# A change to a kernel

A Trainium2 kernel in raw Bass. Each change is traced through the code before it is run; then its result is given, and at the end why.

## The inputs

From the reference program:

~~~python
D_MODEL = 1024
BATCH = 1
SEQ = 2048
DEPTH = 1
DEC_BATCH = 8
DEC_SEQ = 1
PAST_LEN = 16384
PAGE_SIZE = 128
HEAD_DIM = 128
RET_HEADS = 4
RET_W = RET_HEADS * HEAD_DIM
MLA_HEADS = 4
MLA_NOPE = 128
MLA_ROPE = 64
MLA_V = 128
MLA_W = MLA_HEADS * MLA_V
Q_LORA = 384
KV_LORA = 256
MEM_HEADS = 4
MEM_W = MEM_HEADS * HEAD_DIM
N_MEM = 256
D_MIX = RET_W + MLA_W + MEM_W
RET_CHUNK = 128
Q_BLOCK = 128
ROPE_BASE = 10000.0
EPS = 1e-6
MLA_SCALE = (MLA_NOPE + MLA_ROPE) ** -0.5
MEM_SCALE = HEAD_DIM ** -0.5
IN_SIZES = (RET_W, RET_W, RET_W, Q_LORA, KV_LORA, MLA_ROPE, MEM_W, D_MIX)
D_IN = RET_W * 3 + Q_LORA + KV_LORA + MLA_ROPE + MEM_W + D_MIX
kernel_name = 'hybrid_retention_mla_memory_step'
_drawn_inputs = setup_inputs
def setup_inputs(seed: int = 0) -> dict:
    key = jax.random.key(seed)
    ks = jax.random.split(key, 24)
    f32 = jnp.float32
    N_PAGES = PAST_LEN // PAGE_SIZE
    n_used = DEC_BATCH * N_PAGES
    N_PHYS = n_used + n_used // 4
    nrm = lambda k, shape, scale: jax.random.normal(k, shape, f32) * scale
    gain = lambda k, shape: 1.0 + 0.02 * jax.random.normal(k, shape, f32)
    perm = jax.random.permutation(ks[6], N_PHYS)
    page_table = perm[:n_used].reshape(DEC_BATCH, N_PAGES).astype(jnp.int32)
    return {
        'x_prompt': nrm(ks[0], (BATCH, SEQ, D_MODEL), 1.0),
        'x_sample': nrm(ks[1], (DEC_BATCH, DEC_SEQ, D_MODEL), 1.0),
        'mem_prompt': nrm(ks[2], (BATCH, N_MEM, D_MODEL), 1.0),
        'cache_ckv': nrm(ks[3], (DEPTH, N_PHYS, PAGE_SIZE, KV_LORA), 1.0),
        'cache_kpe': nrm(ks[4], (DEPTH, N_PHYS, PAGE_SIZE, MLA_ROPE), 1.0),
        'page_table': page_table,
        'state_ret': nrm(ks[5], (DEPTH, DEC_BATCH, RET_HEADS, HEAD_DIM, HEAD_DIM), 0.1),
        'cache_mem_k': nrm(ks[7], (DEPTH, DEC_BATCH, N_MEM, MEM_HEADS, HEAD_DIM), 1.0),
        'cache_mem_v': nrm(ks[8], (DEPTH, DEC_BATCH, N_MEM, MEM_HEADS, HEAD_DIM), 1.0),
        'norm_g': gain(ks[9], (DEPTH, D_MODEL)),
        'w_in': nrm(ks[10], (DEPTH, D_MODEL, D_IN), D_MODEL ** -0.5),
        'ret_gn_g': gain(ks[11], (DEPTH, RET_W)),
        'mla_qnorm_g': gain(ks[12], (DEPTH, Q_LORA)),
        'w_uq': nrm(ks[13], (DEPTH, Q_LORA, MLA_HEADS, MLA_NOPE + MLA_ROPE), Q_LORA ** -0.5),
        'w_uk': nrm(ks[14], (DEPTH, KV_LORA, MLA_HEADS, MLA_NOPE), KV_LORA ** -0.5),
        'mla_kvnorm_g': gain(ks[15], (DEPTH, KV_LORA)),
        'w_uv': nrm(ks[16], (DEPTH, KV_LORA, MLA_HEADS, MLA_V), KV_LORA ** -0.5),
        'mem_norm_g': gain(ks[17], (DEPTH, D_MODEL)),
        'w_mem_kv': nrm(ks[18], (DEPTH, D_MODEL, 2 * MEM_W), D_MODEL ** -0.5),
        'w_out': nrm(ks[19], (DEPTH, D_MIX, D_MODEL), D_MIX ** -0.5),
        'final_norm_g': gain(ks[20], (D_MODEL,)),
    }
def setup_inputs(seed=0):
    import zlib
    import numpy as np
    out = dict(_drawn_inputs(seed))
    spreads = {}
    factors = {'cache_ckv': 8.0,
     'cache_kpe': 8.0,
     'ret_gn_g': 71.991,
     'mla_qnorm_g': 8.0,
     'mla_kvnorm_g': 8.994,
     'mem_norm_g': 23.714,
     'final_norm_g': 25.174,
     'cache_mem_k': 7.934,
     'cache_mem_v': 6.682}
    for name, (base, spread) in spreads.items():
        noise = np.random.default_rng([zlib.crc32(name.encode()), seed]).standard_normal(out[name].shape)
        drawn = base * np.exp(spread * noise) if base else spread * noise
        out[name] = __import__('jax').numpy.asarray(drawn.astype(out[name].dtype))
    for name, factor in factors.items():
        out[name] = (out[name] * factor).astype(out[name].dtype)
    return out
~~~

## The kernel

This version passes the check below. Parts that the changes do not touch are left out, as marked.

~~~python
from contextlib import ExitStack
import numpy as np
import concourse.bass as bass
from concourse import mybir
F32 = mybir.dt.float32
F32R = mybir.dt.float32r
I32 = mybir.dt.int32
ALU = mybir.AluOpType
ACT = mybir.ActivationFunctionType
AX_X = mybir.AxisListType.X
RMAX = bass.bass_isa.ReduceOp.max
P = 128
D = 1024
# ... lines 14 to 20 left out
QL = 384
KVL = 256
NMEM = 256
MIX = 3 * HEADS * HD
W3 = HEADS * HD
# ... lines 26 to 29 left out
BLOCKS = SEQ // P
# ... lines 31 to 40 left out
class Room:
    def __init__(self, nc, ctx, tag):
        self.nc, self.ctx, self.tag, self.sems = nc, ctx, tag, []
        ctx.callback(self.clear)
    def sb(self, name, shape, dt=F32):
        return self.ctx.enter_context(self.nc.sbuf_tensor(f"{self.tag}_{name}", shape, dt))
    def ps(self, name, shape, dt=F32):
        return self.ctx.enter_context(self.nc.psum_tensor(f"{self.tag}_{name}", shape, dt))
    def sem(self, name):
        self.sems.append(self.nc.alloc_semaphore(f"{self.tag}_{name}"))
        return self.sems[-1]
# ... lines 52 to 108 left out
def project(nc, t):
    with ExitStack() as ctx:
# ... lines 111 to 121 left out
        kv = stage[:, :, :, :].rearrange("p b x n -> p b (x n)")
        with ExitStack() as early:
            def first(name, shape, dt=F32):
                return early.enter_context(nc.sbuf_tensor(f"pn_{name}", shape, dt))
# ... lines 126 to 129 left out
            ident = first("ident", [P, P])
# ... lines 131 to 150 left out
        st_out = [r.sem(f"st_out{j}") for j in range(2)]
# ... lines 152 to 163 left out
        with nc.Block() as block:
# ... lines 165 to 271 left out
            def _(act):
# ... lines 273 to 293 left out
                def split(s):
                    w = STRIPES[s][2]
                    act.wait_ge(w_in[s % 2], 16 * (MEM_STRIPES // 2 + s // 2 + 1))
                    if s == 1:
                        act.wait_ge(xn_ok, SAMPLE + 1)
                        act.wait_ge(kT_out, 16)
                    if s >= 2:
                        act.wait_ge(mm_ok, first_tile[s - 1])
                    act.copy(wh[s % 2][:, :, 0:w], raw[:, s % 2, :, 0:w]).then_inc(w_hi, 1)
# ... lines 303 to 349 left out
            def _(dve):
# ... lines 351 to 379 left out
                def split(s):
                    w = STRIPES[s][2]
                    dve.wait_ge(w_hi, s + 1)
                    dve.tensor_tensor(wl[s % 2][:, :, 0:w], raw[:, s % 2, :, 0:w], wh[s % 2][:, :, 0:w], ALU.subtract).then_inc(w_lo, 1)
                def rotate(n):
# ... lines 385 to 395 left out
                    for a in range(2):
                        last = dve.tensor_tensor(by_sin[:, :, a * half:(a + 1) * half], z[:, :, 1 - a, :],
# ... lines 398 to 456 left out
            def _(pe):
                def turn(b):
# ... lines 459 to 509 left out
                def sample_rows(s, u):
# ... lines 511 to 522 left out
                    if u == rows_at(s)[1]:
                        pe.wait_ge(row4_ok, s + 1)
                        if s >= 1:
                            pe.wait_ge(row_ok, s)
                        pe.matmul(ps_row[:, 0:w], parts[:, :], rows4[:, 0:w], start=True, stop=True).then_inc(row_ps, 1)
                pe.wait_ge(consts, 16)
# ... lines 529 to 539 left out
                pe.wait_ge(w_lo, 1)
                for u in range(BLOCKS):
# ... lines 542 to 545 left out
                    elif u == BLOCKS // 2 + 2:
                        turn(SAMPLE)
                    sample_rows(0, u)
                for s in range(1, len(STRIPES)):
                    pe.wait_ge(w_lo, s + 1)
# ... lines 551 to 555 left out
        self.sem = sem
# ... lines 557 to 561 left out
BATCHES = BLOCKS // BATCH4
WIDE = BATCH4 * P
STAGES = 7
BANKS = 8
# ... lines 566 to 575 stand in the diff
            if i + 1 < BATCHES and 0 <= m - TURN_AFTER < len(TURNS_OF):
                tiles.append(("turn", i + 1, TURNS_OF[m - TURN_AFTER]))
    act, dve, at = Count(), Count(), Count(-1)
    free, high, low, stage = [], [], [], []
    for what, i, k in tiles:
        if k == "kp":
            high.append(act.up())
            low.append(None)
            free.append(("act", act.at))
            stage.append(None)
        elif what == "turn":
            high.append(act.up())
            low.append(dve.up())
            free.append(("dve", dve.at))
            stage.append(None)
        elif k in ("pe0", "pe1"):
            high.append(None)
            low.append(None)
            free.append(("dve", dve.up()))
            stage.append(None)
        elif k in ("pe0s", "pe1s"):
            free.append(("dve", dve.up()))
            high.append(act.up())
            low.append(dve.up())
            stage.append(at.up())
        else:
            high.append(act.up())
            low.append(dve.up())
            free.append(("dve", dve.at))
            stage.append(at.up())
    return tiles, free, high, low, stage
class Begin:
    def __init__(self, nc, ctx, early):
        def sb(to, name, shape, dt=F32R):
            return to.enter_context(nc.sbuf_tensor(f"begin_{name}", shape, dt))
        self.ident = sb(ctx, "ident", [P, P], F32)
# ... lines 612 to 617 stand in the diff
        zc = r.sb("zc", [P, 2, BATCH4, QL + KVL + ROPE])
# ... lines 619 to 625 stand in the diff
        w_k = r.sb("w_k", [P, 2, 2, W3], F32R)
        w_v = r.sb("w_v", [P, 2, 2, W3], F32R)
        gains = r.sb("gains", [P, QL + KVL])
        ident = begin.ident
        square = r.sb("square", [P, QL], mybir.dt.bfloat16)
        square_kv = r.sb("square_kv", [P, KVL], mybir.dt.bfloat16)
        total = r.sb("total", [P, 2, 2, BATCH4])
        stat = r.sb("stat", [P, 3, 2, BATCH4])
# ... lines 634 to 638 left out
        k_parts = r.sb("k_parts", [P, BATCH4, 2, ROPE], F32R)
        xT = r.sb("xT", [P, 2, 2, 5, WIDE], F32R)
        kpT = r.sb("kpT", [P, 2, WIDE], F32R)
        by_cos = r.sb("by_cos", [P, WIDE])
        by_sin = r.sb("by_sin", [P, WIDE])
# ... lines 644 to 661 stand in the diff
            return int(k[-1]) + (3 if k[0:3] == "ckv" else 0)
        with nc.Block() as block:
            @block.sync
            def _(sp):
                first = t["s_zn"][0:WIDE, O_CQ:NAT].rearrange("(x p) n -> p x n", p=P)
                sp.dma_start(zc[:, 0, :, QL:], first[:, :, QL:]).then_inc(zk_in, 16)
# ... lines 668 to 674 stand in the diff
                sp.dma_start(raw_q[:, :, :, :].rearrange("p c h d -> p c (h d)"),
                             t["w_uq"].rearrange("a (c p) h d -> p (a c) (h d)", p=P)).then_inc(q_in, 16)
                for g, (what, i, k) in enumerate(tiles):
                    cols = slice(i * WIDE, (i + 1) * WIDE)
                    if k == "kp":
                        sp.wait_ge(act_ok, high[g])
                        sp.dma_start(t["s_kp"][:, cols], kpT[:, i % 2, :].bitcast(F32)).then_inc(kp_out, 16)
# ... lines 682 to 685 left out
                    of = st[:, o % STAGES, :, :].bitcast(F32)
                    sp.wait_ge(dve_ok, low[g])
                    if k[0] == "v":
                        x = i * BATCH4 + int(k[1])
                        to = t["s_v"][:, :, :, x * HD:(x + 1) * HD].rearrange("h p a d -> p a h d")
                        for a in range(2):
                            sp.dma_start(to[:, a, :, :], of[:, a, :].rearrange("p (h d) -> p h d", h=HEADS)).then_inc(st_out[o % STAGES], 16)
                    elif k[0] == "p":
# ... lines 694 to 702 stand in the diff
                    rows = slice(i * WIDE, (i + 1) * WIDE)
                    pool.dma_start(zc[:, i % 2, :, :], t["s_zn"][rows, O_CQ:NAT].rearrange("(x p) n -> p x n", p=P)).then_inc(z_in[i], 16)
                    pool.dma_start(rot[:, i % 2, :, :], t["c_rot"][rows, 2 * HD:].rearrange("(x p) n -> p x n", p=P)).then_inc(z_in[i], 16)
                def load_turned(i):
                    if i >= 2:
                        pool.wait_ge(dve_ok, free[index["prod", i - 2, "pe1s"]][1])
                    pool.dma_start(rotT[:, i % 2, :, :], t["c_rotT"][:, :, i * WIDE:(i + 1) * WIDE]).then_inc(rot_in[i % 2], 16)
                pool.wait_ge(k_in, 16)
# ... lines 711 to 713 left out
                for i in range(BATCHES):
                    pool.wait_ge(normed, i + 1)
                    rows = slice(i * WIDE, (i + 1) * WIDE)
# ... lines 717 to 720 left out
                    if i + 2 < BATCHES:
                        load(i + 2)
                        load_turned(i + 2)
                    if i == 2:
                        for k in ("k0", "q0", "pe0s"):
                            o = stage[index["prod", 0, k]]
                            pool.wait_ge(st_out[o % STAGES], landed(o))
                        pool.wait_ge(kp_out, 16)
                        pool.dma_start(begin.keys[:, :, :], t["s_k"][0, :, :, 0:WIDE]).then_inc(begin.arrived, 16)
                        pool.dma_start(begin.query[:, :, :], t["s_qn"][0, :, :, 0:WIDE]).then_inc(begin.arrived, 16)
                        for half in range(2):
# ... lines 732 to 737 stand in the diff
            @block.scalar
            def _(act):
                def squares(i, n):
                    act.wait_ge(z_in[i], 32 if i else 16)
                    if i >= 2:
                        act.wait_ge(normed, i - 1)
                    x, w = (slice(0, QL), QL) if n < BATCH4 else (slice(QL, QL + KVL), KVL)
                    act.wait_ge(sq_ok, squared(i) + n)
                    act.activation(square[:, 0:w], zc[:, i % 2, n % BATCH4, x], ACT.Square,
                                   accum_out=total[:, i % 2, n // BATCH4, n % BATCH4:n % BATCH4 + 1]).then_inc(sq_ok, 1)
                def high_part(g):
# ... lines 749 to 751 left out
                    if stage[g] is not None and stage[g] >= STAGES:
                        act.wait_ge(st_out[stage[g] % STAGES], landed(stage[g] - STAGES))
                    if k in ("pe0s", "pe1s"):
                        act.wait_ge(r_ok, 2 * i + int(k[2]) + 1)
                        act.copy(st[:, stage[g] % STAGES, 0, :], turned[:, :]).then_inc(act_ok, 1)
                        return
                    act.wait_ge(mm_ok, g + 1)
                    if k == "kp":
                        if i >= 2:
                            act.wait_ge(kp_out, 16 * (i - 1))
                        act.copy(kpT[:, i % 2, :], ps[:, g % BANKS, :]).then_inc(act_ok, 1)
                    elif what == "turn":
                        if i >= 2:
                            act.wait_ge(mm_ok, index["prod", i - 2, "pe1s"] + 1)
                        act.copy(xT[:, i % 2, 0, part(k), :], ps[:, g % BANKS, :]).then_inc(act_ok, 1)
                    else:
                        act.copy(st[:, stage[g] % STAGES, 0, :], ps[:, g % BANKS, :]).then_inc(act_ok, 1)
# ... lines 769 to 775 stand in the diff
                    high_part(g)
                    if what == "prod" and i + 1 < BATCHES and k in ("k0", "k1"):
                        for n in range(BATCH4):
                            squares(i + 1, BATCH4 * int(k[1]) + n)
                    if i == 0 and k == "cq2":
                        act.wait_ge(q_in, 16)
                        act.copy(w_n[:, 0, :, :, :], raw_q[:, :, :, 0:HD]).then_inc(w_hi, 1)
                    if what == "prod" and i == 0 and k == "v1":
                        act.copy(w_p[:, 0, 0, :, :, :], raw_q[:, :, :, HD:])
                        for n, here, there in halves:
                            last = act.copy(w_p[:, 0, 1, :, :, here], raw_q[:, :, :, HD + there.start:HD + there.stop])
                        last.then_inc(w_hi, 1)
            @block.vector
            def _(dve):
                link = linker(dve, chain)
                def root(i):
                    dve.wait_ge(sq_ok, squared(i + 1))
# ... lines 793 to 797 left out
                def first_root(a):
                    if a == 0:
                        dve.wait_ge(sq_ok, squared(1))
                    link(dve.tensor_scalar(stat[:, 0, a, :], total[:, 0, a, :], 1.0 / (KVL if a else QL), EPS, ALU.mult, ALU.add))
                    inverse_root(dve, link, stat[:, 0, a, :], stat[:, 1, a, :], stat[:, 2, a, :])
                def norm(i, n):
                    j = i % 2
                    if n == 0:
                        if i >= 1:
                            dve.wait_ge(mm_ok, index["turn", i - 1, "cq2"] + 1)
                        if i >= 2:
                            dve.wait_ge(new_out[j], 32 * (i // 2))
                        dve.wait_ge(gk_in, 16)
                        for x in range(BATCH4):
                            last = dve.scalar_tensor_tensor(ckvn[:, j, x, :], zc[:, j, x, QL:QL + KVL], stat[:, 1, 1, x:x + 1],
                                                            gains[:, QL:], ALU.mult, ALU.mult)
                        last.then_inc(ckv_ok, 1)
                    elif n == 1:
                        kp, half = zc[:, j, :, QL + KVL:], ROPE // 2
                        dve.wait_ge(rot0_in, 16)
# ... lines 818 to 822 left out
                        dve.tensor_tensor(k_parts[:, :, 1, :], kpe[:, j, :, :], k_parts[:, :, 0, :], ALU.subtract).then_inc(kp_ok, 1)
                    else:
                        dve.wait_ge(gq_in, 16)
                        for x in range((n - 2) * 2, (n - 1) * 2):
                            last = dve.scalar_tensor_tensor(cqn[:, x, :], zc[:, j, x, 0:QL], stat[:, 1, 0, x:x + 1], gains[:, 0:QL],
                                                            ALU.mult, ALU.mult)
                        if n == 3:
                            last.then_inc(normed, 1)
# ... lines 831 to 837 stand in the diff
                        dve.tensor_tensor(w_n[:, 1, :, :, :], raw_q[:, :, :, 0:HD], w_n[:, 0, :, :, :], ALU.subtract).then_inc(w_lo, 1)
                    else:
                        dve.tensor_tensor(w_p[:, 1, 0, :, :, :], raw_q[:, :, :, HD:], w_p[:, 0, 0, :, :, :], ALU.subtract)
                        for _, here, there in halves:
                            last = dve.tensor_tensor(w_p[:, 1, 1, :, :, here], raw_q[:, :, :, HD + there.start:HD + there.stop],
                                                     w_p[:, 0, 1, :, :, here], ALU.subtract)
                        last.then_inc(w_lo, 1)
                def low_part(g):
# ... lines 846 to 849 left out
                    if k in ("pe0", "pe1"):
                        dve.wait_ge(mm_ok, g + 1)
                        dve.wait_ge(rot_in[i % 2], 16 * (i // 2 + 1))
                        dve.tensor_tensor(by_cos[:, :], bank, rotT[:, i % 2, 0, :], ALU.mult).then_inc(dve_ok, 1)
                        return
                    if k in ("pe0s", "pe1s"):
                        dve.wait_ge(mm_ok, g + 1)
                        dve.tensor_tensor(by_sin[:, :], bank, rotT[:, i % 2, 1, :], ALU.mult).then_inc(dve_ok, 1)
                        dve.wait_ge(dve_ok, free[g][1])
                        dve.tensor_tensor(turned[:, :], by_cos[:, :], by_sin[:, :], ALU.add).then_inc(r_ok, 1)
                        dve.wait_ge(act_ok, high[g])
                        o = stage[g] % STAGES
                        dve.tensor_tensor(st[:, o, 1, :], turned[:, :], st[:, o, 0, :], ALU.subtract).then_inc(dve_ok, 1)
                        return
                    dve.wait_ge(act_ok, high[g])
                    if what == "turn":
                        dve.tensor_tensor(xT[:, i % 2, 1, part(k), :], bank, xT[:, i % 2, 0, part(k), :], ALU.subtract).then_inc(dve_ok, 1)
                    else:
                        o = stage[g] % STAGES
                        dve.tensor_tensor(st[:, o, 1, :], bank, st[:, o, 0, :], ALU.subtract).then_inc(dve_ok, 1)
                dve.wait_ge(zk_in, 16)
                for x in range(BATCH4):
                    kv = zc[:, 0, x, QL:QL + KVL]
# ... lines 873 to 891 left out
            def _(pe):
                THREE = ((0, 0), (1, 0), (0, 1))
                def turn(g):
                    _, i, k = tiles[g]
                    if k == "ckv0":
                        pe.wait_ge(ident_in, 16)
                        pe.wait_ge(ckv_ok, i + 1)
                    if k == "kp":
                        pe.wait_ge(kp_ok, i + 1)
                    if k == "cq0":
                        pe.wait_ge(normed, i + 1)
                    for x in range(BATCH4):
# ... lines 904 to 909 left out
                        mm = pe.transpose(ps[:, g % BANKS, x * P:(x + 1) * P], of, ident[:, :])
                    mm.then_inc(mm_ok, 1)
                def product(g):
                    _, i, k = tiles[g]
                    j = i % 2
                    if k == "k0":
                        pe.wait_ge(dve_ok, low[index["turn", i, "ckv1"]])
# ... lines 917 to 924 stand in the diff
                    out = ps[:, g % BANKS, :]
                    n = int(k[2 if k[0] == "p" else 1])
                    head = slice(n * P, (n + 1) * P)
                    chunks = range(2) if k[0] in "kv" else range(3)
                    steps = [(c, a, b) for c in chunks for a, b in THREE]
                    for c, a, b in steps:
                        first, last = (c, a, b) == steps[0], (c, a, b) == steps[-1]
                        if k[0] == "k":
                            mm = pe.matmul(out, w_k[:, a, c, head], xT[:, j, b, 3 + c, :], start=first, stop=last)
# ... lines 934 to 940 left out
                    mm.then_inc(mm_ok, 1)
                for g, (what, i, k) in enumerate(tiles):
                    if g >= BANKS:
                        who, count = free[g - BANKS]
                        pe.wait_ge(act_ok if who == "act" else dve_ok, count)
# ... lines 946 to 955 left out
class Ahead:
    def __init__(self, nc, ctx):
        def sb(name, shape, dt=F32R):
            return ctx.enter_context(nc.sbuf_tensor(f"ahead_{name}", shape, dt))
        self.raw = [sb(f"raw{c}", [P, 2, D], F32) for c in range(3)]
        self.wh, self.wl = [sb(n, [P, 2, D]) for n in ("wh", "wl")]
        self.cat, self.gate = [sb(n, [P, JC, P], F32) for n in ("cat", "gate")]
        self.ch, self.cl = [sb(n, [P, JC, P]) for n in ("ch", "cl")]
        self.w_in = [nc.alloc_semaphore(f"ahead_w_in{c}") for c in range(3)]
        self.gate_in, self.cat_in, self.w_hi, self.w_ok, self.silu_ok, self.gated_ok, self.hi_ok, self.lo_ok = [
            nc.alloc_semaphore(f"ahead_{n}") for n in "gate_in cat_in w_hi w_ok silu_ok gated_ok hi_ok lo_ok".split()]
        self.sems = self.w_in + [self.gate_in, self.cat_in, self.w_hi, self.w_ok, self.silu_ok, self.gated_ok, self.hi_ok, self.lo_ok]
JC = MIX // P
AHEAD_COLS = 5 * 2 * D + 4 * MIX
# ... lines 970 to 976 stand in the diff
                              for n, of in (("keys", begin.keys), ("query", begin.query), ("q_rot", begin.q_rot))]
        value = [[of_head("value", 0, j) for j in range(BATCHES)]]
        early.close()
        ahead = Ahead(nc, last)
        assert AHEAD_COLS == 4 * 2 * SEQ
        for name, of in (("keys", keys), ("query", query), ("q_rot", q_rot), ("value", value)):
# ... lines 983 to 989 stand in the diff
        ph = r.sb("ph", [P, RING, 2 * PAIR], F32R)
        pl = r.sb("pl", [P, RING, 2 * PAIR], F32R)
        cat = r.sb("cat", [P, 2, PAIR])
# ... lines 993 to 1000 stand in the diff
        cat_out = [r.sem(f"cat_out{j}") for j in range(2)]
        units = [(h, p) for h in range(HEADS) for p in range(PAIRS_Q)]
        def chunks(u, q):
# ... lines 1004 to 1006 left out
        for u in range(len(units)):
            mid = first_chunk[u][0] + len(chunks(u, 0))
            first_chunk[u][1] = mid
            first_chunk.append([mid + len(chunks(u, 1)), 0])
            first_group.append(first_group[-1] + units[u][1] + 1)
        steps = [(u, g) for u, (_, p) in enumerate(units) for g in range(0, p + 1, 2)]
# ... lines 1013 to 1026 left out
        def order():
# ... lines 1028 to 1031 left out
            yield ("turn",) + steps[0]
            for k, (u, g) in enumerate(steps):
# ... lines 1034 to 1038 left out
                if k + 1 < len(steps):
                    yield ("turn",) + steps[k + 1]
# ... lines 1041 to 1044 left out
                    yield ("cat", u, 0)
        LAST = (HEADS - 1) * PAIRS_Q
        w_rows = t["w_out"].rearrange("a (j p) n -> p (a j) n", p=P)
        gate0 = ahead.gate[:, :, :]
# ... lines 1049 to 1055 stand in the diff
                                 cat[:, u % 2, :].rearrange("p (x q) -> p x q", x=2)).then_inc(cat_out[u % 2], 16)
                    if u == LAST:
                        sp.wait_ge(pv_ps, first_group[LAST])
                        for c in range(3):
                            sp.dma_start(ahead.raw[c][:, :, :], w_rows[:, 2 * c:2 * c + 2, :]).then_inc(ahead.w_in[c], 16)
                        sp.dma_start(gate0, t["s_zt"][W3:, 0:P].rearrange("(j p) q -> p j q", p=P)).then_inc(ahead.gate_in, 16)
                    if u == LAST + 1:
                        sp.wait_ge(cat_out[LAST % 2], 16 * (LAST // 2 + 1))
                        sp.dma_start(ahead.cat[:, :, :].rearrange("p j q -> p (j q)"), t["s_cat"][0, :, :]).then_inc(ahead.cat_in, 16)
# ... lines 1065 to 1067 left out
            def _(pool):
                for h in range(HEADS):
                    b = h % 2
                    if h >= 2:
                        pool.wait_ge(pv_ps, first_group[(h - 1) * PAIRS_Q])
# ... lines 1073 to 1078 stand in the diff
                            for half in range(2):
                                pool.dma_start(q_rot[b][j][half * ROPE:(half + 1) * ROPE, :, :],
                                               t["s_qp"][h * ROPE:(h + 1) * ROPE, :, cols]).then_inc(sem, 16)
                        if h == 0 and j >= 1:
                            pool.dma_start(kpT[j][:, :], t["s_kp"][:, cols]).then_inc(kp_in[j], 16)
                        pool.dma_start(value[b][j][:, :, :], t["s_v"][h, :, :, cols]).then_inc(v_in[b][j], 16)
            @block.vector
            def _(dve):
                link = linker(dve, chain)
                def score(u, q, n):
                    s, at = u % ROWS, first_chunk[u][q]
                    if u >= ROWS and (q, n) == (0, 0):
                        dve.wait_ge(pT_ps, first_group[u - ROWS + 1])
                    c, w = chunks(u, q)[n]
                    dve.wait_ge(s_ps, at + n + 1)
                    m = causal[:, 8 * P - w * P:] if n == len(chunks(u, q)) - 1 else causal[:, 0:w * P]
                    dve.tensor_tensor_reduce(out=row[:, s, q, c * P:(c + w) * P], in0=ps_s[:, (at + n) % 3, 0:w * P],
                                             in1=m, scale=1.0, scalar=-3.0e38, op0=ALU.add, op1=ALU.max,
                                             accum_out=chunk_max[:, s, q, n:n + 1]).then_inc(s_ok, 1)
                def bias(u, q):
                    s, n = u % ROWS, len(chunks(u, q))
                    dve.wait_ge(s_ok, first_chunk[u][q] + n)
                    link(dve.reduce_max(soft[:, s, q, 0:1], chunk_max[:, s, q, 0:n], AX_X))
                    dve.tensor_scalar(soft[:, s, q, 1:2], soft[:, s, q, 0:1], -MLA_SCALE, None, ALU.mult).then_inc(bias_ok, 1)
                def normalise(u, q):
                    s = u % ROWS
                    n = (2 * units[u][1] + q + 1) * P
                    dve.wait_ge(exp_ok, 2 * u + q + 1)
                    link(dve.reciprocal(soft[:, s, q, 3:4], soft[:, s, q, 2:3]))
                    dve.tensor_scalar(row[:, s, q, 0:n], row[:, s, q, 0:n], soft[:, s, q, 3:4], None, ALU.mult).then_inc(row_ok, 1)
                def low_part(u, g):
                    n = first_group[u] + g
# ... lines 1111 to 1117 stand in the diff
                    elif what == "exp":
                        bias(u, n)
                    elif what == "norm":
                        normalise(u, n)
                        if (u, n) == (len(units) - 4, 1):
                            dve.wait_ge(ahead.w_hi, 1)
                            dve.tensor_tensor(ahead.wl[:, :, :], ahead.raw[0][:, :, :], ahead.wh[:, :, :], ALU.subtract)\
                               .then_inc(ahead.w_ok, 1)
                        elif (u, n) == (len(units) - 1, 1):
                            dve.wait_ge(ahead.cat_in, 16)
                            dve.wait_ge(ahead.silu_ok, 1)
                            dve.tensor_tensor(ahead.cat[:, :, :], ahead.cat[:, :, :], gate0, ALU.mult).then_inc(ahead.gated_ok, 1)
                    elif what == "turn":
                        for g in groups(u, n):
                            low_part(u, g)
                        if (u, n) == (len(units) - 1, 4):
                            dve.wait_ge(ahead.hi_ok, 1)
                            dve.wait_ge(ahead.gated_ok, 1)
                            dve.tensor_tensor(ahead.cl[:, :, :], ahead.cat[:, :, :], ahead.ch[:, :, :], ALU.subtract)\
                               .then_inc(ahead.lo_ok, 1)
            @block.scalar
            def _(act):
                def exp(u, q):
                    s = u % ROWS
                    n = (2 * units[u][1] + q + 1) * P
                    act.wait_ge(bias_ok, 2 * u + q + 1)
                    act.activation(row[:, s, q, 0:n], row[:, s, q, 0:n], ACT.Exp, bias=soft[:, s, q, 1:2], scale=MLA_SCALE,
                                   accum_out=soft[:, s, q, 2:3]).then_inc(exp_ok, 1)
                def high_part(u, g):
                    n = first_group[u] + g
                    w = width(u, g)
                    act.wait_ge(pT_ps, n + 1)
                    if n >= RING:
                        act.wait_ge(pv_ps, n - RING + 1)
                    act.copy(ph[:, n % RING, 0:w], ps_p[:, n % RING, 0:w]).then_inc(ph_ok, 1)
                for what, u, n in order():
                    if what == "exp":
                        exp(u, n)
                        if (u, n) == (len(units) - 1, 1):
                            act.wait_ge(ahead.gate_in, 16)
                            act.activation(gate0, gate0, ACT.Silu).then_inc(ahead.silu_ok, 1)
                    elif what == "turn":
                        for g in groups(u, n):
                            high_part(u, g)
                        if (u, n) == (len(units) - 5, 2):
                            act.wait_ge(ahead.w_in[0], 16)
                            act.copy(ahead.wh[:, :, :], ahead.raw[0][:, :, :]).then_inc(ahead.w_hi, 1)
                        elif (u, n) == (len(units) - 1, 2):
                            act.wait_ge(ahead.gated_ok, 1)
                            act.copy(ahead.ch[:, :, :], ahead.cat[:, :, :]).then_inc(ahead.hi_ok, 1)
                    elif what == "cat":
                        act.wait_ge(pv_ps, first_group[u + 1])
                        if u >= 2:
                            act.wait_ge(cat_out[u % 2], 16 * (u // 2))
                        act.copy(cat[:, u % 2, :], ps_o[:, 0:PAIR]).then_inc(cat_ok, 1)
            @block.tensor
            def _(pe):
                arrived = set()
                def score(u, q, n):
                    h, p = units[u]
                    b = h % 2
                    for j in range(p // 2 + 1):
# ... lines 1180 to 1186 stand in the diff
                                    pe.wait_ge(kp_in[j], 16)
                    x = 2 * p + q
                    block = slice(x % BATCH4 * P, (x % BATCH4 + 1) * P)
# ... lines 1190 to 1192 left out
                    if at >= 3:
                        pe.wait_ge(s_ok, at - 2)
# ... lines 1195 to 1200 left out
                    pe.matmul(out, xr[:, 1, block], xp[:, of], start=False, stop=True).then_inc(s_ps, 1)
                def turn(u, g):
                    h, p = units[u]
                    n = first_group[u] + g
                    if g == 0:
                        pe.wait_ge(row_ok, 2 * u + 2)
                    if n >= RING:
                        pe.wait_ge(pl_ok, n - RING + 1)
# ... lines 1209 to 1214 left out
                    mm.then_inc(pT_ps, 1)
                def values(u, g):
# ... lines 1217 to 1219 left out
                    if g == 0 and u >= 1:
                        pe.wait_ge(cat_ok, u)
                    if ("v", h, g // 2) not in arrived:
                        arrived.add(("v", h, g // 2))
                        pe.wait_ge(v_in[b][g // 2], 16 * (h // 2 + 1))
                    pe.wait_ge(pl_ok, n + 1)
# ... lines 1226 to 1235 left out
                    mm.then_inc(pv_ps, 1)
                for what, u, n in order():
                    if what == "score":
                        score(u, *n)
                    elif what == "turn":
                        for g in groups(u, n):
                            turn(u, g)
                    elif what == "values":
                        for g in groups(u, n):
                            values(u, g)
    return ahead
def merge(nc, t, ahead, ident):
    with ExitStack() as ctx:
        r = Room(nc, ctx, "mg")
        r.sems.extend(ahead.sems)
        wh = r.sb("wh", [P, JC - 2, D], F32R)
        wl = r.sb("wl", [P, JC - 2, D], F32R)
        wraw = r.sb("wraw", [P, 2, 2, D])
        gain = r.sb("gain", [P, D])
        parts = r.sb("parts", [P, 2, DEC])
        cat = [ahead.cat, r.sb("cat1", [P, JC, P])]
        gate = [ahead.gate, r.sb("gate1", [P, JC, P])]
        silu = r.sb("silu", [P, JC, P])
        gated = r.sb("gated", [P, JC, P])
        ch = [ahead.ch, r.sb("ch1", [P, JC, P], F32R)]
        cl = [ahead.cl, r.sb("cl1", [P, JC, P], F32R)]
        h = r.sb("h", [P, D])
        stat = r.sb("stat", [P, 4])
        s_cat = r.sb("s_cat", [P, JC, DEC])
        s_silu = r.sb("s_silu", [P, JC, DEC])
        s_stat = r.sb("s_stat", [DEC, 4])
        ps = r.ps("ps", [P, 2, D])
        ps_g = r.ps("ps_g", [P, JC, DEC])
        ps_s = r.ps("ps_s", [P, 512])
        ps_f = r.ps("ps_f", [DEC, D])
        (consts, w_ok, chain, s_in, s_gate_ps, s_silu_ok, s_gated_ok, s_clear, s_mm, s_rows_ok, s_ps, s_chain, s_y_ok,
         s_out) = [r.sem(n) for n in ("consts w_ok chain s_in s_gate_ps s_silu_ok s_gated_ok s_clear s_mm s_rows_ok s_ps "
                                      "s_chain s_y_ok s_out").split()]
        w_in = ahead.w_in + [r.sem(f"w_in{c}") for c in range(3, JC // 2)]
# ... lines 1275 to 1277 left out
        w_hi = r.sem("w_hi")
        silu_ok, gated_ok, hi_ok, lo_ok, y_ps, h_ok, y_ok = [
            Mark(r.sem(n)) for n in "silu_ok gated_ok hi_ok lo_ok y_ps h_ok y_ok".split()]
        flat = "p j q -> p (j q)"
        y, x = ahead.raw[1], ahead.raw[2]
        raw = [ahead.raw[0][:, :, :], y[:, :, :], x[:, :, :], wraw[:, 0, :, :], wraw[:, 1, :, :], ahead.raw[0][:, :, :]]
# ... lines 1284 to 1289 left out
        with nc.Block() as block:
            @block.sync
            def _(sp):
# ... lines 1293 to 1311 left out
                sp.dma_start(parts[:, :, :].rearrange("p n b -> p (n b)"), t["c_parts"][:, 0:2 * DEC]).then_inc(consts, 16)
                sp.dma_start(gain[:, :], t["final_norm_g"].unsqueeze(0).to_broadcast([P, D])).then_inc(consts, 16)
# ... lines 1314 to 1429 left out
            def _(pe):
# ... lines 1431 to 1447 left out
                def body(b, i, j, first=False):
                    pe.wait_ge(lo_ok.sem, lo_ok.of(b))
                    pe.wait_ge(h_ok.sem, h_ok.of(b, 2))
                    for c in range(JC):
# ... lines 1452 to 1457 left out
                        high, low = (ahead.wh[:, c, :], ahead.wl[:, c, :]) if c < 2 else (wh[:, c - 2, :], wl[:, c - 2, :])
# ... lines 1459 to 1481 left out
QUADS = 4
# ... lines 1483 to 1498 left out
def sample_attention_and_retention(nc, t, keep):
    with ExitStack() as ctx:
        r = Room(nc, ctx, "sa")
        index, q32, ident, pull, low = keep.index, keep.q32, keep.ident, keep.pull, keep.low
# ... lines 1503 to 1549 left out
        normed = m.sb("normed", [P, HEADS, HD])
# ... lines 1551 to 1574 left out
        with nc.Block() as block:
# ... lines 1576 to 1629 left out
            def _(dve):
# ... lines 1631 to 1634 left out
                def turn(g, n):
# ... lines 1636 to 1682 left out
                def new_state(b):
                    dve.wait_ge(out_ps, b + 1)
                    dve.wait_ge(st_ps, b + 1)
                    for h in range(HEADS):
                        last = dve.scalar_tensor_tensor(state[:, h, :], state[:, h, :], S_DEC[h], bank_b[:, h, :], ALU.mult, ALU.add)
# ... lines 1688 to 1985 left out
class Keep:
    def __init__(self, nc, ctx):
        def sb(name, shape, dt=F32):
            return ctx.enter_context(nc.sbuf_tensor(f"keep_{name}", shape, dt))
        self.index = sb("index", [P, STEPS], I32)
        self.q32 = sb("q32", [P, SETS, 3 * QUADS, QR])
        self.ident = sb("ident", [P, P])
        self.pull = sb("pull", [P, QUADS, QUADS * ROWS_Q])
        self.low = sb("low", [P, 2, SETS])
# ... lines 1995 to 1997 left out
def sample_prepare(nc, t, keep):
    with ExitStack() as ctx:
        r = Room(nc, ctx, "sp")
        index, q32, ident, low0 = keep.index, keep.q32, keep.ident, keep.low[:, 0, :]
# ... lines 2002 to 2008 left out
        w_uk = r.sb("w_uk", [P, 2, HEADS, HD])
# ... lines 2010 to 2049 left out
        q_in = r.sb("q_in", [P, 3, QUADS, HEADS * DEC])
# ... lines 2051 to 2066 left out
        with nc.Block() as block:
# ... lines 2068 to 2128 left out
            def _(dve):
                link = linker(dve, chain)
                def rotate(x, h, d, c, s, out_view):
                    half = d // 2
                    for a in range(2):
                        lo, hi = slice(a * half, (a + 1) * half), slice((1 - a) * half, (2 - a) * half)
                        dve.tensor_tensor(cos[:, 0:h, lo], x[:, :, lo], c[:, lo].unsqueeze(1).to_broadcast([DEC, h, half]), ALU.mult)
                        last = dve.tensor_tensor(sin[:, 0:h, lo], x[:, :, hi], s[:, lo].unsqueeze(1).to_broadcast([DEC, h, half]),
# ... lines 2137 to 2139 left out
                def new_state(b):
                    dve.wait_ge(outer_ps, b + 1)
                    for h in range(HEADS):
                        last = dve.scalar_tensor_tensor(state[:, b, h, :], state[:, b, h, :], G[h],
# ... lines 2144 to 2187 left out
                for s in range(3):
                    last = dve.tensor_tensor(prod[:, s, :, :], q4[:, s, :, :],
# ... lines 2190 to 2414 left out
def shape_tables():
# ... lines 2416 to 2425 left out
    causal = np.zeros((P, 8 * P), f)
# ... lines 2427 to 2456 left out
OUTPUTS = (("y_prompt", (1, SEQ, D)), ("y_sample", (DEC, 1, D)), ("new_ckv_p", (1, 1, SEQ, KVL)),
# ... lines 2458 to 2465 left out
def build(nc, arrays):
# ... lines 2467 to 2470 left out
    with ExitStack() as ctx:
        keep = Keep(nc, ctx)
        sample_prepare(nc, t, keep)
        sample_attention_and_retention(nc, t, keep)
    with ExitStack() as ctx, ExitStack() as last, ExitStack() as early:
        begin = Begin(nc, ctx, early)
        prompt_latent_prepare(nc, t, begin)
        ahead = prompt_latent_attention(nc, t, begin, early, last)
        merge(nc, t, ahead, begin.ident)
def kernel(**inputs):
    import concourse.bacc as bacc
    from concourse.bass_utils import run_bass_kernel_spmd
    nc = bacc.Bacc("TRN2", target_bir_lowering=False, num_devices=1)
    arrays = {name: np.ascontiguousarray(inputs[name]) for name in INPUTS}
    arrays.update(shape_tables())
# ... lines 2486 to 2488 left out
~~~

## The check

Each version is built for the chip and then run in the instruction-level simulator with its race detector on. The run must end, and the outputs must be finite and agree with the reference within bounds. A version can fail by a data race, a semaphore race, a deadlock, NaN or inf, wrong values, a read of memory that it has not written, or a refusal by the build. The simulator fills memory that was never written with NaN and refuses most reads of bytes that still belong to an earlier tile.

## Change 1, to the kernel above

~~~diff
--- before.py
+++ after.py
@@ -566,10 +566,11 @@
 TURNS_OF = ("ckv0", "ckv1", "kp", "cq0", "cq1", "cq2")
 PRODUCTS = tuple(f"{k}{n}" for k in "kvq" for n in range(HEADS)) + ("pe0", "pe0s", "pe1", "pe1s")
 TURN_AFTER = 10
+LAST_PRODUCTS = [k for k in PRODUCTS if k[0] in "kv"] + [k for k in PRODUCTS if k[0] == "p"] + [k for k in PRODUCTS if k[0] == "q"]
 def prepare_plan():
     tiles = [("turn", 0, k) for k in TURNS_OF[0:2]]
     for i in range(BATCHES):
-        for m, k in enumerate(PRODUCTS):
+        for m, k in enumerate(PRODUCTS if i + 1 < BATCHES else LAST_PRODUCTS):
             tiles.append(("prod", i, k))
             if i == 0 and k == "k3":
                 tiles = tiles + [("turn", 0, k) for k in TURNS_OF[2:]]
@@ -612,6 +613,11 @@
         self.kpT = sb(ctx, "kpT", [P, WIDE])
         self.keys, self.query, self.q_rot = [sb(early, n, [P, 2, WIDE]) for n in ("keys", "query", "q_rot")]
         self.arrived = nc.alloc_semaphore("begin_arrived")
+        self.causal = sb(ctx, "causal", [P, 8 * P], F32)
+        self.st_out = [nc.alloc_semaphore(f"begin_st_out{j}") for j in range(STAGES)]
+        self.kp_out = nc.alloc_semaphore("begin_kp_out")
+        self.landed = []
+        self.sems = [self.arrived, self.kp_out] + self.st_out
 def prompt_latent_prepare(nc, t, begin):
     with ExitStack() as ctx:
         r = Room(nc, ctx, "lp")
@@ -619,7 +625,7 @@
         rot = r.sb("rot", [P, 2, BATCH4, 2 * ROPE])
         rotT = r.sb("rotT", [P, 2, 2, WIDE])
         raw_q = r.sb("raw_q", [P, 3, HEADS, HD + ROPE])
-        raw_k = r.sb("raw_k", [P, 2, W3])
+        raw_k = begin.causal[:, :].rearrange("p (c n) -> p c n", c=2)
         raw_v = r.sb("raw_v", [P, 2, W3])
         w_n = r.sb("w_n", [P, 2, 3, HEADS, HD], F32R)
         w_p = r.sb("w_p", [P, 2, 2, 3, HEADS, ROPE], F32R)
@@ -644,18 +650,18 @@
         turned = r.sb("turned", [P, WIDE])
         st = r.sb("st", [P, STAGES, 2, WIDE], F32R)
         ps = r.ps("ps", [P, BANKS, 512])
-        (zk_in, rot0_in, gk_in, gq_in, ident_in, k_in, v_in, q_in, chain, sq_ok, ckv_ok, kp_ok, normed, mm_ok, act_ok, dve_ok, w_hi, w_lo, r_ok, kp_out) = [
-            r.sem(n) for n in ("zk_in rot0_in gk_in gq_in ident_in k_in v_in q_in chain sq_ok ckv_ok kp_ok normed mm_ok act_ok dve_ok w_hi w_lo r_ok "
-                               "kp_out").split()]
+        (zk_in, rot0_in, gk_in, gq_in, ident_in, k_in, v_in, q_in, chain, sq_ok, ckv_ok, kp_ok, normed, mm_ok, act_ok, dve_ok, w_hi, w_lo, r_ok) = [
+            r.sem(n) for n in ("zk_in rot0_in gk_in gq_in ident_in k_in v_in q_in chain sq_ok ckv_ok kp_ok normed mm_ok act_ok dve_ok w_hi w_lo r_ok").split()]
         z_in = [r.sem(f"z_in{i}") for i in range(BATCHES)]
         rot_in = [r.sem(f"rot_in{j}") for j in range(2)]
         new_out = [r.sem(f"new_out{j}") for j in range(2)]
-        st_out = [r.sem(f"st_out{j}") for j in range(STAGES)]
+        st_out, kp_out = begin.st_out, begin.kp_out
         tiles, free, high, low, stage = prepare_plan()
         index = {x: g for g, x in enumerate(tiles)}
         stored = [k for (_, _, k), o in zip(tiles, stage) if o is not None]
         def landed(o):
             return 16 * sum(2 if stored[n][0] == "v" else 1 for n in range(o % STAGES, o + 1, STAGES))
+        begin.landed = [landed(max(o for o in range(len(stored)) if o % STAGES == j)) for j in range(STAGES)]
         def squared(i):
             return max(2 * BATCH4 * i - BATCH4, 0)
         def part(k):
@@ -668,7 +674,7 @@
                 sp.dma_start(gains[:, QL:], t["mla_kvnorm_g"].to_broadcast([P, KVL])).then_inc(gk_in, 16)
                 sp.dma_start(ident[:, :], t["c_ident"]).then_inc(ident_in, 16)
                 sp.dma_start(zc[:, 0, :, 0:QL], first[:, :, 0:QL]).then_inc(z_in[0], 16)
-                sp.dma_start(raw_k[:, :, :], t["w_uk"].rearrange("a (c p) h d -> p (a c) (h d)", p=P)).then_inc(k_in, 16)
+                sp.dma_start(raw_k, t["w_uk"].rearrange("a (c p) h d -> p (a c) (h d)", p=P)).then_inc(k_in, 16)
                 sp.dma_start(gains[:, 0:QL], t["mla_qnorm_g"].to_broadcast([P, QL])).then_inc(gq_in, 16)
                 sp.dma_start(rot[:, 0, :, :], t["c_rot"][0:WIDE, 2 * HD:].rearrange("(x p) n -> p x n", p=P)).then_inc(rot0_in, 16)
                 sp.dma_start(raw_v[:, :, :], t["w_uv"].rearrange("a (c p) h d -> p (a c) (h d)", p=P)).then_inc(v_in, 16)
@@ -694,9 +700,6 @@
                         sp.dma_start(t["s_qp"][int(k[2]) * P:(int(k[2]) + 1) * P, :, cols], of).then_inc(st_out[o % STAGES], 16)
                     else:
                         sp.dma_start(t["s_k" if k[0] == "k" else "s_qn"][int(k[1]), :, :, cols], of).then_inc(st_out[o % STAGES], 16)
-                for o in range(len(stored) - STAGES, len(stored)):
-                    sp.wait_ge(st_out[o % STAGES], landed(o))
-                sp.wait_ge(kp_out, 16 * BATCHES)
             @block.gpsimd
             def _(pool):
                 def load(i):
@@ -732,6 +735,8 @@
                             pool.dma_start(begin.q_rot[half * ROPE:(half + 1) * ROPE, :, :], t["s_qp"][0:ROPE, :, 0:WIDE])\
                                 .then_inc(begin.arrived, 16)
                         pool.dma_start(begin.kpT[:, :], t["s_kp"][:, 0:WIDE]).then_inc(begin.arrived, 16)
+                        pool.wait_ge(w_lo, 1)
+                        pool.dma_start(begin.causal[:, :], t["c_causal"]).then_inc(begin.arrived, 16)
                 for j in range(2):
                     pool.wait_ge(new_out[j], 32 * BATCHES // 2)
             halves = ((0, slice(0, ROPE // 2), slice(ROPE // 2, ROPE)), (1, slice(ROPE // 2, ROPE), slice(0, ROPE // 2)))
@@ -769,7 +774,7 @@
                 for n in range(BATCH4):
                     squares(0, n)
                 act.wait_ge(k_in, 16)
-                act.copy(w_k[:, 0, :, :], raw_k[:, :, :]).then_inc(w_hi, 1)
+                act.copy(w_k[:, 0, :, :], raw_k).then_inc(w_hi, 1)
                 act.wait_ge(v_in, 16)
                 act.copy(w_v[:, 0, :, :], raw_v[:, :, :]).then_inc(w_hi, 1)
                 for g, (what, i, k) in enumerate(tiles):
@@ -831,7 +836,7 @@
                 def weights(n):
                     dve.wait_ge(w_hi, n + 1)
                     if n == 0:
-                        dve.tensor_tensor(w_k[:, 1, :, :], raw_k[:, :, :], w_k[:, 0, :, :], ALU.subtract).then_inc(w_lo, 1)
+                        dve.tensor_tensor(w_k[:, 1, :, :], raw_k, w_k[:, 0, :, :], ALU.subtract).then_inc(w_lo, 1)
                     elif n == 1:
                         dve.tensor_tensor(w_v[:, 1, :, :], raw_v[:, :, :], w_v[:, 0, :, :], ALU.subtract).then_inc(w_lo, 1)
                     elif n == 2:
@@ -917,8 +922,9 @@
                         pe.wait_ge(w_lo, 1)
                     if k == "v0":
                         pe.wait_ge(w_lo, 2)
+                    if k in ("q0", "pe0"):
+                        pe.wait_ge(dve_ok, low[index["turn", i, "cq2"]])
                     if k == "q0":
-                        pe.wait_ge(dve_ok, low[index["turn", i, "cq2"]])
                         pe.wait_ge(w_lo, 3)
                     if k == "pe0":
                         pe.wait_ge(w_lo, 4)
@@ -970,7 +976,7 @@
 def prompt_latent_attention(nc, t, begin, early, last):
     with ExitStack() as ctx:
         r = Room(nc, ctx, "la")
-        r.sems.append(begin.arrived)
+        r.sems.extend(begin.sems)
         def of_head(name, b, j):
             return (early if b == 0 else ctx).enter_context(nc.sbuf_tensor(f"la_{name}{b}_{j}", [P, 2, WIDE], F32R))
         keys, query, q_rot = [[[of if j == 0 else of_head(n, 0, j) for j in range(BATCHES)]]
@@ -983,7 +989,7 @@
             of.append([of_head(name, 1, j) for j in range(BATCHES)])
         kpT = [begin.kpT] + [r.sb(f"kpT{j}", [P, WIDE], F32R) for j in range(1, BATCHES)]
         ident = begin.ident
-        causal = r.sb("causal", [P, 8 * P])
+        causal = begin.causal
         row = r.sb("row", [P, ROWS, 2, SEQ])
         chunk_max = r.sb("chunk_max", [P, ROWS, 2, CHUNK])
         soft = r.sb("soft", [P, ROWS, 2, 4])
@@ -993,8 +999,8 @@
         ps_s = r.ps("ps_s", [P, 3, 512])
         ps_p = r.ps("ps_p", [P, RING, 512])
         ps_o = r.ps("ps_o", [P, 512])
-        consts, chain, s_ps, s_ok, bias_ok, exp_ok, row_ok, pT_ps, ph_ok, pl_ok, pv_ps, cat_ok = [r.sem(n) for n in (
-            "consts chain s_ps s_ok bias_ok exp_ok row_ok pT_ps ph_ok pl_ok pv_ps cat_ok").split()]
+        chain, s_ps, s_ok, bias_ok, exp_ok, row_ok, pT_ps, ph_ok, pl_ok, pv_ps, cat_ok = [r.sem(n) for n in (
+            "chain s_ps s_ok bias_ok exp_ok row_ok pT_ps ph_ok pl_ok pv_ps cat_ok").split()]
         kp_in = [r.sem(f"kp_in{j}") for j in range(BATCHES)]
         in_ = [[r.sem(f"in{b}_{j}") for j in range(BATCHES)] for b in range(2)]
         v_in = [[r.sem(f"v_in{b}_{j}") for j in range(BATCHES)] for b in range(2)]
@@ -1049,7 +1055,6 @@
         with nc.Block() as block:
             @block.sync
             def _(sp):
-                sp.dma_start(causal[:, :], t["c_causal"]).then_inc(consts, 16)
                 for u, (h, p) in enumerate(units):
                     sp.wait_ge(cat_ok, u + 1)
                     sp.dma_start(t["s_cat"][2 * p:2 * p + 2, :, W3 + h * P:W3 + (h + 1) * P].rearrange("x p q -> p x q"),
@@ -1073,6 +1078,11 @@
                     for j in range(BATCHES):
                         cols = slice(j * WIDE, (j + 1) * WIDE)
                         sem = in_[b][j]
+                        if (h, j) == (0, 1):
+                            pool.wait_ge(begin.kp_out, 16 * BATCHES)
+                        if (h, j) == (0, BATCHES - 1):
+                            for o in range(STAGES):
+                                pool.wait_ge(begin.st_out[o], begin.landed[o])
                         if (h, j) != (0, 0):
                             pool.dma_start(keys[b][j][:, :, :], t["s_k"][h, :, :, cols]).then_inc(sem, 16)
                             pool.dma_start(query[b][j][:, :, :], t["s_qn"][h, :, :, cols]).then_inc(sem, 16)
@@ -1111,7 +1121,7 @@
                     w = width(u, g)
                     dve.wait_ge(ph_ok, n + 1)
                     dve.tensor_tensor(pl[:, n % RING, 0:w], ps_p[:, n % RING, 0:w], ph[:, n % RING, 0:w], ALU.subtract).then_inc(pl_ok, 1)
-                dve.wait_ge(consts, 16)
+                dve.wait_ge(begin.arrived, 96)
                 for what, u, n in order():
                     if what == "score":
                         score(u, *n)
@@ -1180,7 +1190,7 @@
                         if (h, j) not in arrived:
                             arrived.add((h, j))
                             if (h, j) == (0, 0):
-                                pe.wait_ge(begin.arrived, 80)
+                                pe.wait_ge(begin.arrived, 96)
                             else:
                                 pe.wait_ge(in_[b][j], 64 * (h // 2 + ((b, j) != (0, 0))))
                                 if h == 0:
~~~

### Trace

1. Hunks in order.
 - The plan: the last batch uses `LAST_PRODUCTS`, in the order k, v, pe, q.
 - `Begin` gains `causal` [128, 1024] F32 (4 KiB) in `ctx`, allocated after `keys`, `query` and `q_rot`, which are in `early`. It also gains `st_out[0..6]`, `kp_out`, `landed` and `sems`.
 - `raw_k` becomes a view of `begin.causal`, and its DMA, its copy and its subtract follow.
 - `st_out` and `kp_out` now belong to `begin`, and `begin.landed` is computed.
 - The sync queue of the prepare block loses its closing waits on `st_out` and `kp_out`.
 - Pool loads `c_causal` after `w_lo` reaches 1.
 - The wait of `q0` on the low part of `cq2` also guards `pe0`.
 - The attention room clears `begin.sems`, takes `begin.causal` and drops `consts`.
 - Pool in attention waits on `kp_out` before (0, 1) and on all `st_out` before (0, 3).
 - DVE and PE wait for `arrived` at 96.

2. The plan. Each batch has 16 products, and 14 of them are staged: 4 k, 4 v, 4 q, pe0s and pe1s. `LAST_PRODUCTS` filters "kv", then "p", then "q", giving 8 + 4 + 4 = 16, each once. Stages stay 0..55. The staged order in batch 3 is k0..k3, v0..v3, pe0s, pe1s, q0..q3. `pe0` now comes before `q0`, so in batch 3 it may be the first reader of the cq parts; the moved wait covers it. `w_lo` at 4 is long met. `by_cos` is still followed directly by `by_sin`. No fault here.

3. `raw_k` on the bytes of `causal`. 2 x 512 = 1024 columns match. The readers are `act.copy(w_k[:, 0, :, :], raw_k)` and the DVE subtract, which waits for `w_hi` and increments `w_lo`. Pool waits for `w_lo` at 1 before overwriting. The subtract comes after the copy, so both reads are finished. The view is a plain F32 SBUF operand and legal.

4. `arrived`. keys 16, query 16, q_rot 2 x 16, kpT 16 and causal 16 make 96. Both waiters want the full total, so no partial count can satisfy them. The sum closes.

5. Do the scratch reads in DRAM stay ordered without the closing waits? Stages 49..55 are the last seven, all in batch 3. For stage o, Act waits for `landed(o - 7)`, so stages up to 48 have landed, which includes all of batches 0..2 (0..41). Loads for j = 1 and 2 therefore read finished data. j = 3 waits for every `begin.landed[o]`, and later heads follow on the same Pool queue. `s_kp` is guarded by `kp_out` at 64 before j = 1. On the DRAM side the removed waits are replaced.

6. The SBUF side of the same stores. The removed waits also kept `st` alive until the DMA queues had read it. Now the sync queue only issues stages 49..55, and the block can end with all seven slots of `st` still being read. The Trainium skill states that only the full completion semaphore shows that a DMA is done. Which attention tensors reuse those bytes?

7. Layout, taking plain stacking in code order. Before `r`: ident 512 + kpT 2048 + 12288 + causal 4096. Offsets below start after these.
 - Prepare: zc 22528, rot 4096, rotT 8192, raw_q 9216, raw_v 4096, w_n and w_p 24576, w_k and w_v 16384, gains 2560, squares 1280, total and stat 160. That is 93088.
 - Lines 634 to 638 are left out; ckvn, kpe and cqn by their uses are about 16384, giving about 109472.
 - k_parts 2048 and xT 40960 bring it to about 152480. kpT 4096, by_cos and by_sin 4096 and turned 2048 put `st` at about 162720 to 191392.
 - Attention: the rest of the b = 0 tensors 13 x 4096 = 53248, b = 1 65536, kpT1..3 6144, so `row` starts at about 124928. `row` takes 16384 x ROWS. ROWS is left out; with 3, it ends at 174080, with 2 at 157696.
 - `ph` and `pl` follow. PSUM has 3 + RING + 1 banks, so RING is at most 4 and each of the two is about 8 KiB. With ROWS = 3 they are at about 174 to 190 KB, inside `st`. With ROWS = 2 `pl` reaches into `st`.

8. When is `ph` first written? In unit 0, `act.copy(ph[:, n % RING, 0:w], ...)` waits only for `pT_ps`. That chain goes back through `row_ok`, `exp_ok` and `s_ps` to `begin.arrived`, and never to the final counts of `st_out`. Unit 0's scores need only j = 0 data, which is already resident. So Act and DVE write bytes that the queued stores of `st` may still be reading. Pool's waits before (0, 3) are on another queue and gate only the j = 3 loads and the loads that follow them on that queue. Nothing printed orders the pair: a data race between a DMA read and an engine write, subject to the unseen sizes.

9. `causal` in the middle of the `early` tensors. Formerly keys, query, q_rot (12 KiB) and the la b = 0 tensors (52 KiB) were a contiguous 64 KiB, and `early.close()` let `Ahead` cover exactly that, as `assert AHEAD_COLS == 4 * 2 * SEQ` demands. The tensors go on being used after the close. Now `causal` lies at 12..16 KiB of a span of 68.
 - If freeing resets a stack pointer, `Ahead` covers 0..64. `ahead.raw[1]` (8..16) lies on `causal`, which head 3 still reads, and keys[1][0] starts at 64, on the last 4 KiB of value[0][3].
 - If holes are filled first-fit, raw[0] takes 0..8, raw[1] does not fit in the remaining 4 KiB and goes past `causal`, and the 4 KiB keys[1][0] falls exactly into 8..12, which is q_rot[0][0].
 - If the allocator insists on last-in first-out release, the build stops.

10. Follow the two overlays. Pool for h = 1 has no wait (`if h >= 2`), so keys[1][0] is loaded at once after head 0's loads. With first-fit, PE's head-0 reads of q_rot[0][0] are unordered with that write. With the pointer reset, the write meets the DMA into value[0][3] and its PE reads. Both are races as well. The assertion itself still holds, so it warns of nothing.

11. Semaphores. `begin.sems` are in `r.sems` of the attention room, so they are cleared there. `st_out` keeps its counts across the rooms, and the waits want final totals. No different increment can meet them.

12. Weighing. DRAM order, counts and the plan hold. Two independent memory faults remain: `st` is released with stores in flight, under `ph`, `pl` and `row`; and the hole made by `causal` breaks the exact overlay of `Ahead` on the b = 0 tensors. Both lead the race detector to unordered accesses, the first already in unit 0. The alternative is a build refusal for out-of-order release. The forecast is a data race.

Verdict before the run: it fails with a data race (chance of passing: 12 in 100).

### Result

The version was refused by the build.

~~~text
AssertionError: sbuf begin_q_rot freed in non-stack order
  line 2496, in kernel: build(nc, {name: (a.shape, mybir.dt.from_np(a.dtype)) for name, a in arrays.items()})
  line 2488, in build: ahead = prompt_latent_attention(nc, t, begin, early, last)
  line 985, in prompt_latent_attention: early.close()
~~~

## Trying a fix

Step 9, third case: `early.close()` frees `begin_q_rot` while `begin_causal`, from `ctx`, lies above it. `causal` must precede the `early` tensors. Steps 6 to 8 stand too: `st`, and likewise `kpT`, are put under b = 1 tensors, which Pool loads after its `st_out` and `kp_out` waits.

~~~diff
--- before.py
+++ after.py
@@ -612,7 +612,7 @@
         self.ident = sb(ctx, "ident", [P, P], F32)
         self.kpT = sb(ctx, "kpT", [P, WIDE])
+        self.causal = sb(ctx, "causal", [P, 8 * P], F32)
         self.keys, self.query, self.q_rot = [sb(early, n, [P, 2, WIDE]) for n in ("keys", "query", "q_rot")]
         self.arrived = nc.alloc_semaphore("begin_arrived")
-        self.causal = sb(ctx, "causal", [P, 8 * P], F32)
         self.st_out = [nc.alloc_semaphore(f"begin_st_out{j}") for j in range(STAGES)]
         self.kp_out = nc.alloc_semaphore("begin_kp_out")
@@ -629,4 +629,6 @@
         raw_v = r.sb("raw_v", [P, 2, W3])
         w_n = r.sb("w_n", [P, 2, 3, HEADS, HD], F32R)
+        st = r.sb("st", [P, STAGES, 2, WIDE], F32R)
+        kpT = r.sb("kpT", [P, 2, WIDE], F32R)
         w_p = r.sb("w_p", [P, 2, 2, 3, HEADS, ROPE], F32R)
         w_k = r.sb("w_k", [P, 2, 2, W3], F32R)
@@ -645,9 +647,7 @@
         k_parts = r.sb("k_parts", [P, BATCH4, 2, ROPE], F32R)
         xT = r.sb("xT", [P, 2, 2, 5, WIDE], F32R)
-        kpT = r.sb("kpT", [P, 2, WIDE], F32R)
         by_cos = r.sb("by_cos", [P, WIDE])
         by_sin = r.sb("by_sin", [P, WIDE])
         turned = r.sb("turned", [P, WIDE])
-        st = r.sb("st", [P, STAGES, 2, WIDE], F32R)
         ps = r.ps("ps", [P, BANKS, 512])
         (zk_in, rot0_in, gk_in, gq_in, ident_in, k_in, v_in, q_in, chain, sq_ok, ckv_ok, kp_ok, normed, mm_ok, act_ok, dve_ok, w_hi, w_lo, r_ok) = [
~~~

The `early` tensors become the top of the stack and contiguous again. Counted from the start of room `lp`, `st` and `kpT` take 60416 to 93184, inside the b = 1 range 53248 to 118784, so only Pool loads issued after both waits overwrite them. The space total is unchanged. The left-out clearing code and left-out readers remain a risk, as does a race in the longer overlap; the printed orderings make passing likelier than not. Chance of passing: 77 in 100.

The patched version was refused by the build.

~~~text
AssertionError: ran out of SBUF while allocating tensor mg_h (dt.float32[128, 1024]); need 4096B, have 1312B (base=228032, top=229344)
  line 2496, in kernel: build(nc, {name: (a.shape, mybir.dt.from_np(a.dtype)) for name, a in arrays.items()})
  line 2489, in build: merge(nc, t, ahead, begin.ident)
  line 1272, in merge: h = r.sb("h", [P, D])
  line 46, in sb: return self.ctx.enter_context(self.nc.sbuf_tensor(f"{self.tag}_{name}", shape, dt))
~~~

### A second try, on top of the first

The first fault is gone: `early.close()` passes and building reaches `merge`, where another fault that it hid now shows. The allocation of `mg_h` needs 4096B and has 1312B, so 2784B are missing. The change moved `causal`, P rows of 8 * P float32 values, 4096B each, from the attention room to the outer `ctx`, so it now stays allocated through `merge`. The small tensors printed after `h` need space too, and the left-out allocations, if any, likely fit as before. `causal` lies below the live `Ahead` tensors, so stack order forbids freeing it there. Its last use is in the attention block. `h` is [P, D] with D = 1024, the same shape, type and size. Giving `h` those bytes restores the former total exactly and keeps the early load of the mask.

~~~diff
--- before.py
+++ after.py
@@ -1255,5 +1255,5 @@
                             values(u, g)
     return ahead
-def merge(nc, t, ahead, ident):
+def merge(nc, t, ahead, ident, causal):
     with ExitStack() as ctx:
         r = Room(nc, ctx, "mg")
@@ -1270,5 +1270,5 @@
         ch = [ahead.ch, r.sb("ch1", [P, JC, P], F32R)]
         cl = [ahead.cl, r.sb("cl1", [P, JC, P], F32R)]
-        h = r.sb("h", [P, D])
+        h = causal
         stat = r.sb("stat", [P, 4])
         s_cat = r.sb("s_cat", [P, JC, DEC])
@@ -2487,5 +2487,5 @@
         prompt_latent_prepare(nc, t, begin)
         ahead = prompt_latent_attention(nc, t, begin, early, last)
-        merge(nc, t, ahead, begin.ident)
+        merge(nc, t, ahead, begin.ident, begin.causal)
 def kernel(**inputs):
     import concourse.bacc as bacc
~~~

After `h` takes no new space, the base for `stat` is 228032, as it was before the change, and 1312B remain for it, `s_cat`, `s_silu` and `s_stat`, about 800B by their shapes. The mask is last read before the attention block ends, so `merge` may overwrite it, as it overwrites other attention bytes. The new risk is the first simulator run: the moved `st` and `kpT`, and semaphores whose clearing code is left out. Chance of passing: 80 in 100.

The patched version passed the check.

The run confirms that the stack order and the space total now hold; it does not show the moves of `st` and `kpT` to be needed, and nothing was run on a chip. The patch cures both refusals, adds no wait and gives up no overlap. The first try's "The space total is unchanged" holds only against the version of change 1. Against the kernel before it, `causal` added 4096B in `merge`, and the first try did not count that room.

## Why change 1 failed

SBUF tensors allocated as they are here must be freed in stack order, newest first; the message of the first refusal shows that stack order is required. Before the change nothing allocated through `ctx` stood above the `early` tensors: `causal` was `r.sb("causal", ...)`, made after the close.

The second rule is that a tensor in an outer stack counts in every later room until that stack closes. Formerly `causal` went with the attention room, before `merge` filled almost all that was left.

On a chip. The build refuses this version, so no program exists and nothing reaches a chip.

The trace in hindsight. Step 9 reached the right place and named the outcome ("If the allocator insists on last-in first-out release, the build stops"), but left it as one of three guesses, and step 12 ranked it below the races. Every race needs a program; a refusal at `early.close()` comes before any of them, so it had to be settled first. Step 10 built races on layouts that never arise.

The trace followed `causal` through the prepare and attention rooms only. No step counted the space of `merge`, which the longer life of `causal` overfilled.

Steps 6 to 8 raise a separate fault: `st` released with stores in flight beneath tensors that wait for no `st_out`. It rests on an assumed `ROWS`. These steps leave out `kpT`. The patched version places `st` and `kpT` under tensors that Pool loads after its waits. No run had the old placement of `st` without the closing waits in a program that built, so whether the check would have reported the race is not shown.

To carry over. When an SBUF tensor is added to an exit stack or moved to another one, list the SBUF allocations in order with their owners and replay each close: allocated as they are here, every SBUF tensor freed must be the newest SBUF tensor alive. Then add the tensor's bytes to every later room that runs before its own stack closes. Settle both before any race that supposes a particular layout.
